# A change to a kernel

A Trainium2 kernel in raw Bass. Each change is traced through the code before it is run; then its result is given, and at the end why.

## The inputs

From the reference program:

~~~python
D_MODEL = 2048
BATCH = 1
SEQ = 256
DEPTH = 1
D_MIX = D_MODEL
D_CONF = D_MIX // 2
D_SC = D_MIX - D_CONF
CONF_KERNEL = 31
SC_KERNEL = 3
D_IN_PROJ = 2 * D_CONF + 3 * D_SC
PEER_HEADS = 8
N_KEYS = 128
N_EXPERTS = N_KEYS * N_KEYS
D_KEY = 256
D_HALF = D_KEY // 2
TOPK_HALF = 16
TOPK = 16
TOKEN_BLOCK = 128
LN_EPS = 1e-5
DEEPNORM_ALPHA = (2.0 * DEPTH) ** 0.25
DEEPNORM_BETA = (8.0 * DEPTH) ** -0.25
kernel_name = 'hybrid_conformer_shortconv_peer_layer'
_drawn_inputs = setup_inputs
def setup_inputs(seed: int = 0) -> dict:
    key = jax.random.key(seed)
    ks = jax.random.split(key, 20)
    f32 = jnp.float32
    L = DEPTH
    def nrm(k, shape, scale):
        return jax.random.normal(k, shape, f32) * scale
    return {
        'x': jax.random.normal(ks[0], (BATCH, SEQ, D_MODEL), f32),
        'w_in': nrm(ks[1], (L, D_MODEL, D_IN_PROJ), D_MODEL ** -0.5),
        'b_in': nrm(ks[2], (L, D_IN_PROJ), 0.02),
        'conf_conv_w': nrm(ks[3], (L, CONF_KERNEL, D_CONF), CONF_KERNEL ** -0.5),
        'conf_conv_b': nrm(ks[4], (L, D_CONF), 0.02),
        'conf_ln_g': 1.0 + nrm(ks[5], (L, D_CONF), 0.02),
        'conf_ln_b': nrm(ks[6], (L, D_CONF), 0.02),
        'sc_conv_w': nrm(ks[7], (L, SC_KERNEL, D_SC), SC_KERNEL ** -0.5),
        'sc_conv_b': nrm(ks[8], (L, D_SC), 0.02),
        'w_out': nrm(ks[9], (L, D_MIX, D_MODEL), D_MIX ** -0.5 * DEEPNORM_BETA),
        'b_out': nrm(ks[10], (L, D_MODEL), 0.02),
        'ln1_g': 1.0 + nrm(ks[11], (L, D_MODEL), 0.02),
        'ln1_b': nrm(ks[12], (L, D_MODEL), 0.02),
        'w_q': nrm(ks[13], (L, D_MODEL, PEER_HEADS * D_KEY), D_MODEL ** -0.5),
        'sub_keys': nrm(ks[14], (L, PEER_HEADS, 2, N_KEYS, D_HALF), D_HALF ** -0.5),
        'peer_u': nrm(ks[15], (L, N_EXPERTS, D_MODEL), D_MODEL ** -0.5),
        'peer_v': nrm(ks[16], (L, N_EXPERTS, D_MODEL), DEEPNORM_BETA),
        'ln2_g': 1.0 + nrm(ks[17], (L, D_MODEL), 0.02),
        'ln2_b': nrm(ks[18], (L, D_MODEL), 0.02),
    }
def setup_inputs(seed=0):
    import zlib
    import numpy as np
    out = dict(_drawn_inputs(seed))
    spreads = {}
    factors = {'conf_ln_g': 2.901, 'conf_ln_b': 3.508, 'sc_conv_b': 2.734, 'ln2_g': 2.826, 'ln2_b': 2.842}
    for name, (base, spread) in spreads.items():
        noise = np.random.default_rng([zlib.crc32(name.encode()), seed]).standard_normal(out[name].shape)
        drawn = base * np.exp(spread * noise) if base else spread * noise
        out[name] = __import__('jax').numpy.asarray(drawn.astype(out[name].dtype))
    for name, factor in factors.items():
        out[name] = (out[name] * factor).astype(out[name].dtype)
    return out
~~~

## The kernel

This version passes the check below. Parts that the changes do not touch are left out, as marked.

~~~python
import concourse.bass as bass
from concourse import mybir
from contextlib import ExitStack
P = 128
T = 256
TB = T // P
D = 2048
KT = D // P
HALF = KT // 2
CONF_TILES = 8
SC_TILES = 8
TAPS = 31
SC_TAPS = 3
HEADS = 8
TOPK = 16
N_KEYS = 128
DCH = 512
NCH = D // DCH
GROUP = 4
GROUPS = N_KEYS // GROUP
QUARTER = 32
GROUPS_Q = QUARTER // GROUP
BATCH = 8
PARTS = 2
LOWER = 2.0 ** 11
EXPONENT = 0x7F800000
FRACTION = 0x007FFFFF
ONE = 0x3F800000
ALPHA = 2.0 ** 0.25
EPS = 1e-5
RAW = 4
SPLIT = 4
LEAD = 3
HLEAD = LEAD + 1
AHEAD = 6
UP_FIRST = 8
UP_LOOPS = 8
U_CONF = 0
U_SC = U_CONF + 2 * 2 * CONF_TILES
U_OUT = U_SC + 3 * 2 * SC_TILES
U_Q = U_OUT + NCH * HALF
U_PRE = U_Q + 2 * 2 * HEADS
U_MAIN = U_PRE + AHEAD * GROUP * 2
STEP = 4
GSTEP = GROUP * STEP
U_TAIL = U_MAIN + (GROUPS - AHEAD) * GSTEP
U_END = U_TAIL + AHEAD * 2 * GROUP
X1_ORDER = [(0, 0), (0, 1), (0, 2), (1, 0), (1, 1), (0, 3), (1, 2), (1, 3)]
X1_HALF = 5
LN2_VECTOR = [(0, 0), (0, 1), (1, 0), (1, 1), (1, 2)]
LN2_POOL = [(0, 3), (0, 2), (1, 3)]
PC_B = 0
PC_CW = PC_B + 2 * CONF_TILES + 3 * SC_TILES
PC_CB = PC_CW + CONF_TILES * TAPS
PC_LG = PC_CB + CONF_TILES
PC_LB = PC_LG + CONF_TILES
PC_SW = PC_LB + CONF_TILES
PC_SB = PC_SW + SC_TILES * SC_TAPS
PC_END = PC_SB + SC_TILES
def build(nc, x_t, x_nat, w_in, w_out, w_q, u_w, v_w, params, sub_keys, b_out, ln1_g, ln1_b, ln2_g, ln2_b, out):
    f32 = mybir.dt.float32
    f32r = mybir.dt.float32r
    bf16 = mybir.dt.bfloat16
    f16 = mybir.dt.float16
    u32 = mybir.dt.uint32
    ALU = mybir.AluOpType
    ACT = mybir.ActivationFunctionType
    AX = mybir.AxisListType
    ds = bass.ds
    ctx = ExitStack()
    with ctx:
        def sb(name, shape, dt, where=ctx):
            return where.enter_context(nc.sbuf_tensor(name, shape, dt))
        def sem(name):
            return ctx.enter_context(nc.semaphore(name))
        raw = sb("raw", [P, RAW, HALF * P], f32)
        w_hi = [sb(f"w_hi{i}", [P, HALF * P], f32r) for i in range(SPLIT)]
        w_lo = [sb(f"w_lo{i}", [P, HALF * P], f32r) for i in range(SPLIT)]
        xt_hi = sb("xt_hi", [P, KT, T], f32r)
        xt_lo = sb("xt_lo", [P, KT, T], f32r)
        acc = sb("acc", [P, TB, D], f32)
        iota = sb("iota", [P, P], f32)
        iota_t = sb("iota_t", [P, P, BATCH], f16)
        ident = sb("ident", [P, P], f32)
        stats = sb("stats", [P, TB, NCH, 6], f32)
        mv = sb("mv", [P, TB, 2], f32)
        rstd = sb("rstd", [P, TB, 1], f32)
        neg_mean = sb("neg_mean", [P, TB, 1], f32)
        early = ExitStack()
# ... lines 90 to 143 left out
        bank = [ctx.enter_context(nc.psum_tensor(f"bank{i}", [P, DCH], f32)) for i in range(8)]
        y_banks = [[bank[6], bank[7]], [bank[4], bank[5]], [bank[1], bank[3]], [bank[0], bank[2]]]
        def x1_bank(b, d):
            return bank[d if b else NCH + d]
        USED0, GLU0, S0, TAPS0, SC0, GATES0 = 1, 2, 2, 1, 1, 2
        raw_in = [sem(f"raw_in{i}") for i in range(RAW)]
        hi_done = sem("hi_done")
        lo_done = [sem(f"lo_done{i}") for i in range(SPLIT)]
        used = sem("used")
        xt_in = [sem(f"xt_in{i}") for i in range(4)]
# ... lines 154 to 191 left out
        s_ready = sem("s_ready")
        rt = sem("rt")
        rt_exp_in = sem("rt_exp_in")
        rt_exp = sem("rt_exp")
        sel_done = sem("sel_done")
        sel_tr = sem("sel_tr")
        tabs_copied = sem("tabs_copied")
        tabs_done = sem("tabs_done")
        gelu_done = sem("gelu_done")
        oh_first = sem("oh_first")
        oh_chain = sem("oh_chain")
        oh1_first = sem("oh1_first")
        oh_done = sem("oh_done")
        g_done = sem("g_done")
        gates_up = sem("gates_up")
        gates_done = sem("gates_done")
        cf_done = sem("cf_done")
        chi_done = sem("chi_done")
        clo_done = sem("clo_done")
        acc_done = sem("acc_done")
        ln2_in = sem("ln2_in")
        ln2_rstd = sem("ln2_rstd")
        neg_done = sem("neg_done")
        normed = sem("normed")
        pool_ln = sem("pool_ln")
        fin = sem("fin")
        fin_pool = sem("fin_pool")
        y0_done = sem("y0_done")
        v0_done = sem("v0_done")
        out_done = sem("out_done")
        block = ctx.enter_context(nc.Block())
        PER_HEAD = 2 * 11 + 2 + 12
        def batches(g, j):
            if isinstance(g, int) and g == 0:
                for r in range(2):
                    n = 2 * j + r
                    yield n + T // BATCH, QUARTER, QUARTER, BATCH * n, n % 2
            else:
                q = (g + 1) // GROUPS_Q + 1
                n = GROUP * ((g + 1) % GROUPS_Q) + j
                yield GROUP * (g + 1) + j + T // BATCH, QUARTER * q, QUARTER * (q % 2), BATCH * n, j % 2
        def wait_lo(engine, u, slot_u):
            slot = slot_u % SPLIT
            engine.wait_ge(lo_done[slot], u - slot + SPLIT)
        def vector_takes(u):
            if U_Q <= u < U_PRE + 2 * UP_FIRST:
                return u % SPLIT == 0 and u != U_Q
            return u % 2 == 0
        @block.sync
        def _(sp):
            def load(slot, src, u=None):
                if u is not None:
                    wait_lo(sp, u - RAW, slot)
                sp.dma_start(raw[:, slot, :], src).then_inc(raw_in[slot], 16)
            def load_x(c):
                sp.dma_start(xt_raw[:, 4 * c:4 * c + 4, :], x_t[:, 4 * c:4 * c + 4, :]).then_inc(xt_in[c], 16)
            load(0, w_in[0])
            load_x(0)
            load_x(1)
            load(1, w_in[1])
            load_x(2)
            load_x(3)
            load(2, w_in[2])
            load(3, w_in[3])
            def stream(src, base, first, end):
                with sp.Fori(first // RAW, end // RAW) as i:
                    for s in range(RAW):
                        load(s, src[RAW * i + s], base + RAW * i + s)
            stream(w_in, 0, RAW, 4 * RAW)
            sp.dma_start(acc[:, :, :], x_nat.rearrange("(b p) d -> p b d", p=P)).then_inc(xn_in, 16)
            stream(w_in, 0, 4 * RAW, 7 * RAW)
            sp.dma_start(bo[:, :], b_out.to_broadcast([P, D])).then_inc(bo_in, 16)
            stream(w_in, 0, 7 * RAW, 10 * RAW)
            sp.dma_start(keys[:, :], sub_keys).then_inc(keys_in, 16)
            stream(w_in, 0, 10 * RAW, U_OUT)
            stream(w_out, U_OUT, 0, U_Q - U_OUT)
            for dst, src in ((ln_g, ln1_g), (ln_b, ln1_b)):
                sp.dma_start(dst, src.to_broadcast([P, D])).then_inc(ln1_in, 16)
            stream(w_q, U_Q, 0, U_PRE - U_Q)
            stream(u_w, U_PRE, 0, U_MAIN - U_PRE)
            with sp.Fori(0, (U_TAIL - U_MAIN) // STEP) as i:
                for s in range(STEP):
                    load(s, v_w[2 * i + s] if s < 2 else u_w[2 * AHEAD * GROUP + 2 * i + s - 2],
                         U_MAIN + STEP * i + s)
            with sp.Fori(0, (U_END - U_TAIL) // RAW) as i:
                for s in range(RAW):
                    load(s, v_w[2 * GROUP * (GROUPS - AHEAD) + RAW * i + s], U_TAIL + RAW * i + s)
            sp.wait_ge(cf_done, 24 * GROUP)
            for dst, src in ((ln2g, ln2_g), (ln2b, ln2_b)):
                sp.dma_start(dst, src.to_broadcast([P, D])).then_inc(ln2_in, 16)
            for n, (b, d) in enumerate(LN2_VECTOR):
                sp.wait_ge(fin, n + 1)
                sp.dma_start(out[b * P:(b + 1) * P, d * DCH:(d + 1) * DCH],
                             acc[:, b, d * DCH:(d + 1) * DCH]).then_inc(out_done, 16)
            sp.wait_ge(out_done, 16 * NCH * TB)
        @block.gpsimd
        def _(pool):
            nc.gpsimd.iota(iota[:, :], [[1, P]], base=0, channel_multiplier=0,
                           allow_small_or_imprecise_dtypes=True).then_inc(iota_done, 1)
            pool.wait_ge(iota_done, 1)
            nc.gpsimd.tensor_copy(iota_t[:, :, :], iota[:, :].unsqueeze(2).to_broadcast([P, P, BATCH]))\
                .then_inc(iota_done, 1)
            nc.gpsimd.memset(ident[:, :], 0.0).then_inc(pool_done, 1)
            nc.gpsimd.memset(ones[:, :], 1.0 / (CONF_TILES * P)).then_inc(pool_done, 1)
            nc.gpsimd.memset(apad[:, :, 0:TAPS - 1], 0.0).then_inc(pool_done, 1)
            nc.gpsimd.memset(scpad[:, 0:SC_TAPS - 1], 0.0).then_inc(pool_done, 1)
            pool.wait_ge(pool_done, 4)
            nc.gpsimd.affine_select(out=ident[:, :], in_=ident[:, :], compare_op=ALU.not_equal, fill=1.0,
                                    base=0, pattern=[[-1, P]], channel_multiplier=1).then_inc(pool_done, 1)
            def stream_rest(first, end):
                assert first % RAW == 0 and end % RAW == 0
                with pool.Fori(first // RAW, end // RAW) as i:
                    for s in range(RAW):
                        if not vector_takes(end - RAW + s):
                            pool.wait_ge(hi_done, RAW * i + s + 1)
                            nc.gpsimd.tensor_tensor(w_lo[s][:, :], raw[:, s, :], w_hi[s][:, :].bitcast(f32),
                                                    ALU.subtract).then_inc(lo_done[s], SPLIT)
            stream_rest(0, U_Q)
            pool.wait_ge(hi_done, U_Q + 1)
            nc.gpsimd.tensor_tensor(w_lo[0][:, :], raw[:, 0, :], w_hi[0][:, :].bitcast(f32),
                                    ALU.subtract).then_inc(lo_done[0], SPLIT)
            stream_rest(U_Q, U_PRE + 2 * UP_FIRST)
            stream_rest(U_PRE + 2 * UP_FIRST, U_END)
            pool.wait_ge(ln2_in, 32)
            for n, (b, d) in enumerate(LN2_POOL):
                sl = slice(d * DCH, (d + 1) * DCH)
                pool.wait_ge(normed, 2 * n + 2)
                nc.gpsimd.tensor_tensor(acc[:, b, sl], acc[:, b, sl], ln2g[:, sl], ALU.mult).then_inc(pool_ln, 1)
                pool.wait_ge(pool_ln, n + 1)
                nc.gpsimd.tensor_tensor(acc[:, b, sl], acc[:, b, sl], ln2b[:, sl], ALU.add).then_inc(fin_pool, 1)
        @block.scalar
        def _(act):
            def hi(u, slot_u):
                act.wait_ge(raw_in[slot_u % RAW], 16 // RAW * (u - slot_u % RAW) + 16)
                if not isinstance(u, int) or u >= SPLIT:
                    act.wait_ge(used, USED0 + u - (SPLIT - 1))
                nc.scalar.activation(w_hi[slot_u % SPLIT][:, :], raw[:, slot_u % RAW, :], ACT.Copy).then_inc(hi_done, 1)
            def x_hi(c):
                act.wait_ge(xt_in[c], 16)
                nc.scalar.activation(xt_hi[:, 4 * c:4 * c + 4, :], xt_raw[:, 4 * c:4 * c + 4, :],
                                     ACT.Copy).then_inc(xhi_done, 1)
            hi(0, 0)
            act.dma_start(prm[:, :], params).then_inc(prm_in, 16)
            x_hi(0)
            x_hi(1)
            hi(1, 1)
            x_hi(2)
            x_hi(3)
            hi(2, 2)
            hi(3, 3)
            act.wait_ge(prm_in, 16)
            with act.Fori(0, CONF_TILES // 2) as i:
                for b in range(2):
                    u = U_CONF + 8 * i + 4 * b
                    t = 2 * i + b
                    for s in range(3):
                        hi(u + HLEAD + s, U_CONF + 4 * b + HLEAD + s)
                    act.wait_ge(used, USED0 + u + 4)
                    act.wait_ge(glu_done, GLU0 + t - 1)
                    nc.scalar.activation(sig[:, b, :], bank[2 + b][:, 0:T], ACT.Sigmoid,
                                         bias=prm[:, ds(PC_B + 2 * t + 1, 1)]).then_inc(sig_done, 1)
                    hi(u + HLEAD + 3, U_CONF + 4 * b + HLEAD + 3)
            for s in range(2):
# ... lines 355 to 370 left out
            def stream_hi(first, n):
                for u in range(first, first + n):
                    hi(u, u)
            o = U_OUT + HLEAD
            stream_hi(o + 2, 7)
            act.wait_ge(cen_done, 1)
# ... lines 377 to 402 left out
            with act.Fori(0, HEADS // 2) as i:
                for b in range(4):
                    u = U_Q + 8 * i + 2 * b
                    t = 4 * i + b
                    hi(u + HLEAD, U_Q + 2 * b + HLEAD)
                    act.wait_ge(used, USED0 + u + 2)
                    act.wait_ge(s_ready, SC0 + t)
                    nc.scalar.activation(q_t[b % 2][:, :], bank[b % 2][:, 0:T], ACT.Copy).then_inc(qt_done, 1)
                    hi(u + HLEAD + 1, U_Q + 2 * b + HLEAD + 1)
            def gelu(c, bank_no, u_next, again=True):
                act.wait_ge(used, USED0 + u_next)
                if again:
                    act.wait_ge(clo_done, c - AHEAD * GROUP + 1)
                nc.scalar.activation(stash[:, ds(c % (AHEAD * GROUP), 1), :].rearrange("p a t -> p (a t)"),
                                     bank[bank_no][:, 0:T], ACT.Gelu).then_inc(gelu_done, 1)
            def gates_out(m, slot, t0, b):
                act.wait_ge(g_done, m + 1)
                nc.scalar.activation(gates[:, ds(slot, QUARTER), ds(t0, BATCH)].rearrange("p e t -> p t e"),
                                     bank[2 + b][:, :].rearrange("p (t w e) -> p t w e", w=2, e=QUARTER)[:, :, 0, :],
                                     ACT.Copy).then_inc(gates_up, 1)
            def coef_hi(c, r, j):
                act.wait_ge(cf_done, c + 1)
                nc.scalar.activation(c_hi[r][:, j, :],
                                     stash[:, ds(c % (AHEAD * GROUP), 1), :].rearrange("p a t -> p (a t)"),
                                     ACT.Copy).then_inc(chi_done, 1)
# ... lines 428 to 438 left out
            def up_pair(i, last):
                u = U_PRE + 2 * UP_FIRST + 4 * i + HLEAD
                ur = U_PRE + 2 * UP_FIRST + HLEAD
                for n in range(4):
                    m = 4 * i + n
                    if not (last and n == 3):
                        gates_out(m, 0, BATCH * m, n % 2)
                    if last and n == 2:
# ... lines 447 to 452 left out
            with act.Fori(0, UP_LOOPS - 1) as i:
                up_pair(i, False)
            up_pair(UP_LOOPS - 1, True)
            def group(g, par, ups, builds):
                for j in range(GROUP):
                    if ups:
                        u, ur = U_MAIN + GSTEP * g + STEP * j, U_MAIN + STEP * j
                    else:
                        u, ur = U_TAIL + 2 * GROUP * (g - GROUPS + AHEAD) + 2 * j, U_TAIL + 2 * j
                    if not (isinstance(g, int) and g == GROUPS - 1):
                        coef_hi(GROUP * (g + 1) + j, (par + 1) % 2, j)
                    n = STEP if ups else 2
                    for s in range(n):
                        if s == n - 1 and builds:
                            for m, _, slot, t0, r in batches(g, j):
                                gates_out(m, slot, t0, r)
                        if not (isinstance(u, int) and u + HLEAD + s >= U_END):
                            hi(u + HLEAD + s, ur + HLEAD + s)
                    if ups:
                        gelu(GROUP * (g + AHEAD) + j, j % 2, u + STEP)
            group(0, 0, True, True)
            with act.Fori(0, 11) as p:
                for b in range(2):
                    group(2 * p + 1 + b, 1 + b, True, True)
            for g in range(23, GROUPS - AHEAD):
                group(g, g % 2, True, False)
            with act.Fori((GROUPS - AHEAD) // 2, GROUPS // 2 - 1) as p:
                for b in range(2):
                    group(2 * p + b, b, False, False)
            for g in range(GROUPS - 2, GROUPS):
                group(g, g % 2, False, False)
            n_normed = 0
            for b in range(TB):
                act.wait_ge(ln_var, TB + b + 1)
                nc.scalar.activation(rstd[:, b, :], mv[:, b, 1:2], ACT.Sqrt).then_inc(ln_std, 1)
                nc.scalar.activation(neg_mean[:, b, :], mv[:, b, 0:1], ACT.Copy, scale=-1.0).then_inc(neg_done, 1)
                act.wait_ge(neg_done, b + 1)
                mine = [d for block, d in LN2_POOL if block == b]
                for d in mine:
                    nc.scalar.activation(acc[:, b, d * DCH:(d + 1) * DCH], acc[:, b, d * DCH:(d + 1) * DCH],
                                         ACT.Identity, bias=neg_mean[:, b, :]).then_inc(normed, 1)
                    n_normed += 1
                    act.wait_ge(ln2_rstd, b + 1)
                    act.wait_ge(normed, n_normed)
                    nc.scalar.activation(acc[:, b, d * DCH:(d + 1) * DCH], acc[:, b, d * DCH:(d + 1) * DCH],
                                         ACT.Copy, scale=rstd[:, b, :]).then_inc(normed, 1)
                    n_normed += 1
            for n, (b, d) in enumerate(LN2_POOL):
                act.wait_ge(fin_pool, n + 1)
                act.dma_start(out[b * P:(b + 1) * P, d * DCH:(d + 1) * DCH],
                              acc[:, b, d * DCH:(d + 1) * DCH]).then_inc(out_done, 16)
        @block.vector
        def _(dve):
            tt = nc.vector.tensor_tensor
            ts = nc.vector.tensor_scalar
            stt = nc.vector.scalar_tensor_tensor
            def lo(u, slot_u):
                if vector_takes(slot_u):
                    dve.wait_ge(hi_done, u + 1)
                    tt(w_lo[slot_u % SPLIT][:, :], raw[:, slot_u % RAW, :], w_hi[slot_u % SPLIT][:, :].bitcast(f32),
                       ALU.subtract).then_inc(lo_done[slot_u % SPLIT], SPLIT)
            def stream_lo(first, n):
                for u in range(first, first + n):
                    lo(u, u)
            credits = ((used, USED0), (glu_done, GLU0), (s_done, S0), (taps_done, TAPS0), (s_ready, SC0),
                       (gates_done, GATES0))
            for n, (credit, count) in enumerate(credits):
                nc.vector.memset(stats[:, 0, 0, n:n + 1], 0.0).then_inc(credit, count)
            def x_lo(c):
                dve.wait_ge(xhi_done, c + 1)
                tt(xt_lo[:, 4 * c:4 * c + 4, :], xt_raw[:, 4 * c:4 * c + 4, :],
                   xt_hi[:, 4 * c:4 * c + 4, :].bitcast(f32), ALU.subtract).then_inc(xlo_done, 1)
            lo(0, 0)
            for c in range(4):
                x_lo(c)
            lo(2, 2)
            dve.wait_ge(prm_in, 16)
            dve.wait_ge(pool_done, 5)
            def tap(t, k, first_wait):
                a = apad[:, ds(t, 1), k:k + T]
                w = prm[:, ds(PC_CW + TAPS * t + k, 1)]
                s = cacc[:, k % 2, ds(t, 1), :]
                dve.wait_ge(taps_done, TAPS0 + first_wait)
                if k == 0:
                    i = ts(s, a, w, prm[:, ds(PC_CB + t, 1)], ALU.mult, ALU.add)
                elif k == 1:
                    i = ts(s, a, w, None, ALU.mult)
                else:
                    i = stt(s, a, w, s, ALU.mult, ALU.add)
                i.then_inc(taps_done, 1)
            chain = [0]
            def link(ins):
                chain[0] += 1
                ins.then_inc(ln_chain, 1)
                return chain[0]
            def chunk(b, d):
                return acc[:, b, d * DCH:(d + 1) * DCH]
            def add_chunk(b, d, psum):
                return link(tt(chunk(b, d), psum[:, :], chunk(b, d), ALU.add))
            def chunk_stats(b, d, added):
                dve.wait_ge(ln_chain, added)
                return link(nc.vector.bn_stats(stats[:, b, d, :], chunk(b, d)))
            def moments(b):
                dve.wait_ge(ln_chain, chain[0])
                dve.wait_ge(ln_chain, link(nc.vector.bn_aggr(mv[:, b, :],
                                                             stats[:, b, :, :].rearrange("p c s -> p (c s)"))))
                nc.vector.tensor_scalar_add(mv[:, b, 1:2], mv[:, b, 1:2], EPS).then_inc(ln_var, 1)
            def inverse(b, count):
                dve.wait_ge(ln_std, count)
                return link(nc.vector.reciprocal(rstd[:, b, :], rstd[:, b, :]))
            def centre(b, d, g):
                return link(stt(chunk(b, d), chunk(b, d), mv[:, b, 0:1], g[:, d * DCH:(d + 1) * DCH],
                                ALU.subtract, ALU.mult))
            def scale(b, d, b_, needs, done):
                dve.wait_ge(ln_chain, needs)
                stt(chunk(b, d), chunk(b, d), rstd[:, b, :], b_[:, d * DCH:(d + 1) * DCH],
                    ALU.mult, ALU.add).then_inc(done, 1)
            def x1_lo(n):
                b, d = X1_ORDER[n]
                dve.wait_ge(x1hi_done, n + 1)
                tt(xt_lo[:, 4 * d:4 * d + 4, b * P:(b + 1) * P], x1_bank(b, d)[:, :].rearrange("p (k t) -> p k t", t=P),
                   xt_hi[:, 4 * d:4 * d + 4, b * P:(b + 1) * P].bitcast(f32), ALU.subtract).then_inc(x1lo_done, 1)
            H1 = 14
            stream_lo(U_CONF + LEAD, 4)
            with dve.Fori(0, CONF_TILES // 2) as i:
                for b in range(2):
                    u = U_CONF + 8 * i + 4 * (b + 1) + LEAD
                    t = 2 * i + b
                    dve.wait_ge(sig_done, t + 1)
# ... lines 582 to 584 left out
                    for s in range(4):
                        for k in range(H1 * s // 4, H1 * (s + 1) // 4):
                            tap(t, k, H1 * t + max(k - 1, 0))
                        lo(u + s, U_CONF + 4 * (b + 1) + LEAD + s)
            dve.wait_ge(xn_in, 16)
            dve.wait_ge(bo_in, 16)
            for b in range(TB):
                stt(acc[:, b, :], acc[:, b, :], ALPHA, bo[:, :], ALU.mult, ALU.add).then_inc(xres_done, 1)
                stream_lo(U_SC + LEAD + 4 + b, 1)
            T1 = H1 * CONF_TILES
            H2 = TAPS - H1
            LO_AT = (1, 4, 7, 10, 13, H2 - 1)
            MIX_AT = 9
            with dve.Fori(0, SC_TILES // 4) as i:
                for b in range(4):
                    u = U_SC + 24 * i + 6 * (b + 1) + LEAD
                    t = 4 * i + b
                    col = PC_B + 2 * CONF_TILES + 3 * t
                    def short_conv(step):
                        if step == 0:
                            return stt(scpad[:, 2:2 + T], bank[b % 2][:, 0:T], prm[:, ds(col, 1)], hval[:, b % 2, :],
                                       ALU.add, ALU.mult)
                        if step == 1:
                            return ts(sct[:, 0, :], scpad[:, 0:T], prm[:, ds(PC_SW + 3 * t, 1)],
                                      prm[:, ds(PC_SB + t, 1)], ALU.mult, ALU.add)
                        if step < 4:
                            tap_no = step - 1
                            return stt(sct[:, (step + 1) % 2, :], scpad[:, tap_no:tap_no + T],
                                       prm[:, ds(PC_SW + 3 * t + tap_no, 1)], sct[:, step % 2, :], ALU.mult, ALU.add)
                        return stt(smix[:, :], bank[4 + b % 2][:, 0:T], prm[:, ds(col + 2, 1)], sct[:, 0, :],
                                   ALU.add, ALU.mult)
                    dve.wait_ge(h_done, t + 1)
                    for k in range(H2):
# ... lines 618 to 622 left out
                        if k in LO_AT:
                            s = LO_AT.index(k)
                            lo(u + s, U_SC + 6 * (b + 1) + LEAD + s)
                        if k == MIX_AT:
                            dve.wait_ge(s_hi_done, t + 1)
                            tt(mix_lo[:, ds(CONF_TILES + t, 1), :].rearrange("p a t -> p (a t)"), smix[:, :],
                               mix_hi[:, ds(CONF_TILES + t, 1), :].bitcast(f32).rearrange("p a t -> p (a t)"),
                               ALU.subtract).then_inc(s_done, 1)
            o = U_OUT + LEAD
            dve.wait_ge(taps_done, TAPS0 + T1 + H2 * CONF_TILES)
            tt(cacc[:, 0, :, :], cacc[:, 0, :, :], cacc[:, 1, :, :], ALU.add).then_inc(cconv_done, 1)
            dve.wait_ge(cconv_done, 1)
            def sum_tiles(src, done):
                n = CONF_TILES // 2
                tt(cacc[:, 1, 0:n, :], cacc[:, src, 0:n, :], cacc[:, src, n:2 * n, :], ALU.add).then_inc(done, 1)
                for k in range(1, 3):
                    n //= 2
                    dve.wait_ge(done, k)
                    tt(cacc[:, 1, 0:n, :], cacc[:, 1, 0:n, :], cacc[:, 1, n:2 * n, :], ALU.add).then_inc(done, 1)
# ... lines 642 to 644 left out
            tt(cacc[:, 0, :, :], cacc[:, 0, :, :], bank[0][:, 0:T].unsqueeze(1).to_broadcast([P, CONF_TILES, T]),
               ALU.subtract).then_inc(cen_done, 1)
            dve.wait_ge(sq_done, 1)
            sum_tiles(1, sqsum_done)
# ... lines 649 to 660 left out
            for h in range(2):
                dve.wait_ge(a_hi_done, h + 1)
                tt(mix_lo[:, 4 * h:4 * h + 4, :], cacc[:, 1, 4 * h:4 * h + 4, :],
                   mix_hi[:, 4 * h:4 * h + 4, :].bitcast(f32), ALU.subtract).then_inc(a_lo_done, 1)
                stream_lo(o + 14 + h, 1)
            lo_next = o + 16
            dve.wait_ge(xres_done, 2)
            for d in range(NCH - 1):
                stream_lo(lo_next, o + 21 + 4 * d - lo_next)
                lo_next = o + 21 + 4 * d
                dve.wait_ge(used, USED0 + U_OUT + 4 * (NCH + d + 1))
                added = [add_chunk(b, d, y_banks[d][b]) for b in range(TB)]
                for b in range(TB):
                    chunk_stats(b, d, added[b])
            stream_lo(lo_next, U_Q + LEAD - lo_next)
            d = NCH - 1
            dve.wait_ge(y0_done, 1)
# ... lines 678 to 686 left out
            scale(0, 2, ln_b, c02, x1_done)
            dve.wait_ge(used, USED0 + U_Q)
            chunk_stats(1, d, add_chunk(1, d, y_banks[d][1]))
            moments(1)
# ... lines 691 to 707 left out
            NEG = -3.0e38
            def top16(src, rest, v, idx, first):
# ... lines 710 to 717 left out
                for n, step in enumerate(steps):
                    for b in range(TB):
                        if needs[n] is not None:
                            dve.wait_ge(rt, first + 2 * needs[n] + b + 1)
                            dve.nop(nofuse=True)
                        step(b).then_inc(rt, 1)
            dve.wait_ge(iota_done, 2)
            dve.wait_ge(x1lo_done, 8)
            stream_lo(U_Q + LEAD, 6 - LEAD)
            nc.vector.tensor_copy(iota16[:, :, :], iota[:, 0:TOPK].unsqueeze(2).to_broadcast([P, TOPK, TOPK]))\
                .then_inc(iota_done, 1)
            nc.vector.memset(ssum[:, :, :], 0.0).then_inc(rt, PER_HEAD)
            with dve.Fori(0, HEADS // 2) as i:
                for b4 in range(4):
# ... lines 732 to 734 left out
                    dve.wait_ge(s_ready, SC0 + t + 1)
                    dve.nop(nofuse=True)
                    top16(lambda b: bank[2 + b4 % 2][:, b * P:(b + 1) * P],
                          lambda b: srest[:, b, :],
                          lambda b, e: hv[b4 % 2][:, b, 8 * e:8 * e + 8],
                          lambda b, e: hidx[b4 % 2][:, b, 8 * e:8 * e + 8], r0)
                    lo(U_Q + 8 * i + 2 * b4 + 6, U_Q + 2 * b4 + 6)
                    dve.wait_ge(rt, r0 + 10)
                    nc.vector.tensor_copy(hidx_f[:, :, ds(t, 1), :].rearrange("p b a k -> p b (a k)"),
                                          hidx[b4 % 2][:, :, :]).then_inc(rt, 1)
                    if b4 % 2:
# ... lines 746 to 751 left out
                        dve.wait_ge(rt, r1 + 2)
                        dve.nop(nofuse=True)
                        top16(lambda b: cand[:, b, :, :].rearrange("p a k -> p (a k)"),
                              lambda b: crest[:, b, :],
# ... lines 756 to 762 left out
            R = [PER_HEAD * (HEADS + 1)]
            def link_rt(ins):
                R[0] += 1
                ins.then_inc(rt, 1)
            lo_units = [u for u in range(U_PRE + 5, U_PRE + 2 * UP_FIRST + LEAD) if vector_takes(u)]
            def lo_next_unit():
                u = lo_units.pop(0)
                lo(u, u)
            dve.wait_ge(rt, R[0])
            tt(sel[:, 2], tv[:, :, :, :], tv[:, :, :, 0:1].to_broadcast([P, TB, HEADS, TOPK]),
               ALU.subtract).then_inc(rt_exp_in, 1)
            link_rt(nc.vector.tensor_single_scalar(tab_u[:, 0], tci[:, :, :, :], 4, ALU.logical_shift_right))
            link_rt(nc.vector.tensor_single_scalar(tab_u[:, 1], tci[:, :, :, :], 15, ALU.bitwise_and))
# ... lines 776 to 780 left out
            def matches(n):
                half, b = decodes[n]
                link_rt(tt(eq[n % 2][:, :, :, :], tab_f[:, half, b].unsqueeze(2).to_broadcast([P, HEADS, TOPK, TOPK]),
                        iota16[:, :, :].unsqueeze(1).to_broadcast([P, HEADS, TOPK, TOPK]), ALU.is_equal))
# ... lines 785 to 821 left out
            dve.wait_ge(tabs_done, 5)
            tt(gate_r[:, :], gate_m[:, :].bitcast(f32), gate_t[:, 0, :], ALU.subtract).then_inc(tabs_done, 1)
            dve.wait_ge(tabs_done, 6)
            nc.vector.tensor_scalar_mul(gate_t[:, 1, :], gate_r[:, :], LOWER).then_inc(tabs_done, 1)
            dve.wait_ge(tabs_done, 7)
            dve.wait_ge(tabs_copied, 2)
            def onehot2(m, key0, t0):
                if not (isinstance(m, int) and m == 0):
                    dve.wait_ge(oh_chain, m)
                tt(oh2[:, :, :], iota_t[:, ds(key0, QUARTER), :],
                   tab2[:, ds(t0, BATCH)].unsqueeze(1).to_broadcast([P, QUARTER, BATCH]), ALU.is_equal)\
                    .then_inc(oh_first, 1)
            def onehot1(m, t0, b):
                if not (isinstance(m, int) and m < 2):
                    dve.wait_ge(g_done, m - 1)
                tt(oh1[b][:, :, :], iota_t[:, :, :],
                   tab1[:, ds(t0, BATCH)].unsqueeze(1).to_broadcast([P, P, BATCH]), ALU.is_equal).then_inc(oh1_first, 1)
            def gated(m, t0, b):
                dve.wait_ge(oh1_first, m + 1)
                tt(oh1[b][:, :, :], oh1[b][:, :, :],
                   gate_p[:, ds(t0, BATCH)].unsqueeze(1).to_broadcast([P, P, BATCH]), ALU.mult).then_inc(oh_done, 1)
                dve.wait_ge(oh_first, m + 1)
                tt(oh2g[b][:, :, :, :], oh2[:, :, :].unsqueeze(1).to_broadcast([P, PARTS, QUARTER, BATCH]),
                   gate_t[:, :, ds(t0, BATCH)].unsqueeze(2).to_broadcast([P, PARTS, QUARTER, BATCH]),
                   ALU.mult).then_inc(oh_chain, 1)
            def build(m, key0, t0, b):
                onehot2(m, key0, t0)
                onehot1(m, t0, b)
                gated(m, t0, b)
            def gates_add(m, slot, t0, b):
                dve.wait_ge(gates_up, m + 1)
                sl = gates[:, ds(slot, QUARTER), ds(t0, BATCH)].rearrange("p e t -> p t e")
                stt(sl, bank[2 + b][:, :].rearrange("p (t w e) -> p t w e", w=2, e=QUARTER)[:, :, 1, :],
                    1.0 / LOWER, sl, ALU.mult, ALU.add).then_inc(gates_done, 1)
# ... lines 856 to 859 left out
            def stashed(c):
                return stash[:, ds(c % (AHEAD * GROUP), 1), :].rearrange("p a t -> p (a t)")
            def coef(c, slot, gates_needed):
                dve.wait_ge(gelu_done, c + 1)
                dve.wait_ge(gates_done, GATES0 + gates_needed)
                tt(stashed(c), stashed(c), gates[:, ds(slot, 1), :].rearrange("p a t -> p (a t)"),
                   ALU.mult).then_inc(cf_done, 1)
            def coef_lo(c, r, j):
                dve.wait_ge(chi_done, c + 1)
                tt(c_lo[r][:, j, :], stashed(c), c_hi[r][:, j, :].bitcast(f32), ALU.subtract).then_inc(clo_done, 1)
            def first_coefficients():
                for c in range(0, GROUP, 2):
                    for n in range(c, c + 2):
                        coef(n, n, T // BATCH)
                    for n in range(c, c + 2):
                        coef_lo(n, 0, n)
            def up_pair(i, last):
                u = U_PRE + 2 * UP_FIRST + 4 * i + LEAD
                ur = U_PRE + 2 * UP_FIRST + LEAD
                for n in range(2 if last else 4):
                    m = 4 * i + n
                    gates_add(m, 0, BATCH * m, n % 2)
                    build(m + 2, 0, BATCH * (m + 2), n % 2)
                    lo(u + n, ur + n)
                if last:
                    for n in range(2, 4):
                        gates_add(4 * i + n, 0, BATCH * (4 * i + n), n % 2)
                    first_coefficients()
                    for n in range(2, 4):
                        lo(u + n, ur + n)
            with dve.Fori(0, UP_LOOPS - 1) as i:
                up_pair(i, False)
            up_pair(UP_LOOPS - 1, True)
            dve.wait_ge(xres_done, 3)
            for n in range(2):
                build(T // BATCH + n, QUARTER, BATCH * n, n)
            def add_v(u_next, c, b2):
                dve.wait_ge(used, USED0 + u_next)
                for b in range(TB):
                    sl = acc[:, b, c * DCH:(c + 1) * DCH]
                    i = tt(sl, bank[4 + 2 * (b2 % 2) + b][:, :], sl, ALU.add)
                i.then_inc(acc_done, 1)
            def group(g, par, ups, builds):
                g_last = isinstance(g, int) and g == GROUPS - 1
                more = not g_last
                for j in range(GROUP):
                    if ups:
# ... lines 907 to 911 left out
                    if isinstance(g, int) and g == 0:
                        coef(c, GROUP + j, T // BATCH)
                        lo(u + LEAD, ur + LEAD)
                        coef_lo(c, 1, j)
                        for s in range(1, 3):
                            lo(u + LEAD + s, ur + LEAD + s)
                        add_v(u + 2, j, j)
                        for m, key0, slot, t0, r in turn:
                            gates_add(m, slot, t0, r)
                            if m + 2 < 2 * GROUP + T // BATCH:
                                build(m + 2, key0, t0 + 2 * BATCH, r)
                        lo(u + LEAD + 3, ur + LEAD + 3)
                        continue
                    m, key0, slot, t0, r = turn[0] if builds else (None,) * 5
                    def split(s):
                        if not (isinstance(u, int) and u + LEAD + s >= U_END):
                            lo(u + LEAD + s, ur + LEAD + s)
                    if more:
                        coef(c, GROUP * ((g + 1) % (2 * GROUPS_Q)) + j, (T // BATCH) * ((g + 1) // GROUPS_Q + 1))
# ... lines 931 to 953 left out
                    if builds:
                        gates_add(m, slot, t0, j % 2)
            group(0, 0, True, True)
            with dve.Fori(0, 11) as p:
                for b in range(2):
                    group(2 * p + 1 + b, 1 + b, True, True)
            for g in range(23, GROUPS - AHEAD):
                group(g, g % 2, True, False)
            with dve.Fori((GROUPS - AHEAD) // 2, GROUPS // 2 - 1) as p:
                for b in range(2):
# ... lines 964 to 989 left out
        def _(pe):
            mm = nc.tensor.matmul
            def stationary_unit(u, slot_u, half, dst, x_ready=None):
                wait_lo(pe, u, slot_u)
                hi_w, lo_w = w_hi[slot_u % SPLIT], w_lo[slot_u % SPLIT]
                for k in range(HALF):
                    kk = HALF * half + k
# ... lines 997 to 1022 left out
            def out_units(u0, k0, d, first, last):
                whole = not (last and d == NCH - 1)
                for n, blocks in [(n, [0, 1]) for n in range(4)] if whole else [(n, [b]) for b in (0, 1) for n in range(4)]:
                    wait_lo(pe, u0 + n, u0 + n)
                    hi_w, lo_w = w_hi[(u0 + n) % SPLIT], w_lo[(u0 + n) % SPLIT]
                    for k in range(2):
                        kk = k0 + 2 * n + k
                        if u0 < U_OUT + 4:
                            pe.wait_ge(s_done, S0 + kk - CONF_TILES + 1)
                        if u0 == U_OUT + 4 * NCH and k == 0:
                            pe.wait_ge(a_lo_done, n // 2 + 1)
                        st, en = first and n == 0 and k == 0, last and n == 3 and k == 1
# ... lines 1035 to 1045 left out
            for d in range(2):
                out_units(U_OUT + 4 * d, CONF_TILES, d, True, False)
            pe.wait_ge(csum_done, 3)
            mm(bank[0][:, 0:T], ones[:, :], cacc[:, 1, 0, :], start=True, stop=True).then_inc(mean_done, 1)
            out_units(U_OUT + 8, CONF_TILES, 2, True, False)
            pe.wait_ge(sqsum_done, 3)
            mm(bank[2][:, 0:T], ones[:, :], cacc[:, 1, 0, :], start=True, stop=True).then_inc(var_done, 1)
            pe.wait_ge(veps_done, 1)
            out_units(U_OUT + 12, CONF_TILES, 3, True, False)
            for d in range(NCH):
                out_units(U_OUT + 16 + 4 * d, 0, d, False, True)
            pe.wait_ge(pool_done, 5)
            def transpose_x1(n):
                b, d = X1_ORDER[n]
                pe.wait_ge(x1_done, n + 1)
                for k in range(4):
                    i = nc.tensor.transpose(x1_bank(b, d)[:, k * P:(k + 1) * P],
                                            acc[:, b, d * DCH + k * P:d * DCH + (k + 1) * P], ident[:, :])
                i.then_inc(x1_tr, 1)
# ... lines 1065 to 1067 left out
            def scores(t, b4, h_pair):
                pe.wait_ge(qt_done, t + 1)
                pe.wait_ge(rt, PER_HEAD * (2 * h_pair + b4 // 2) + 11 * (b4 % 2) + 6)
                for b in range(TB):
                    i = mm(bank[2 + b4 % 2][:, b * P:(b + 1) * P], q_t[b4 % 2][:, b * P:(b + 1) * P],
                           keys[:, ds(N_KEYS * t, N_KEYS)], start=True, stop=True)
                i.then_inc(s_ready, 1)
            def q_tiles(i, last):
                for b4 in range(4):
                    n = 2 * b4
                    stationary_unit(U_Q + 8 * i + n + 1, U_Q + n + 1, 1, bank[b4 % 2][:, 0:T])
                    if not (last and b4 == 3):
                        stationary_unit(U_Q + 8 * i + n + 2, U_Q + n + 2, 0, bank[(b4 + 1) % 2][:, 0:T])
                    scores(4 * i + b4, b4, i)
            pe.wait_ge(x1lo_done, X1_HALF)
            stationary_unit(U_Q, U_Q, 0, bank[0][:, 0:T])
            for n in range(X1_HALF, TB * NCH):
                transpose_x1(n)
            pe.wait_ge(x1lo_done, 8)
            with pe.Fori(0, HEADS // 2 - 1) as i:
                q_tiles(i, False)
            q_tiles(HEADS // 2 - 1, True)
            def up(c, c_ring, u, ur, between=None):
                if not (isinstance(c, int) and c < 2):
                    pe.wait_ge(gelu_done, c - 1)
                for h in range(2):
                    stationary_unit(u + h, ur + h, h, bank[c_ring % 2][:, 0:T])
                    if h == 0 and between:
                        between()
            def transpose_selections():
                pe.wait_ge(sel_done, 1)
                for w in range(3):
                    for b in range(TB):
                        i = nc.tensor.transpose(bank[4 + w][:, b * P:(b + 1) * P],
                                                sel[:, w, b].rearrange("p h k -> p (h k)"), ident[:, :])
                i.then_inc(sel_tr, 1)
            for c in range(UP_FIRST):
                up(c, c, U_PRE + 2 * c, U_PRE + 2 * c, transpose_selections if c == UP_FIRST - 1 else None)
            def gate_batch(m, b):
                pe.wait_ge(oh_done, m + 1)
                pe.wait_ge(oh_chain, m + 1)
                if not (isinstance(m, int) and m < 2):
                    pe.wait_ge(gates_done, GATES0 + m - 1)
                for t in range(BATCH):
                    i = mm(bank[2 + b][:, 2 * t * QUARTER:2 * (t + 1) * QUARTER], oh1[b][:, :, t],
                           oh2g[b][:, :, :, t].rearrange("p w e -> p (w e)"), start=True, stop=True)
                i.then_inc(g_done, 1)
            def up_pair(i, last):
                for b in range(2):
                    m = 4 * i + 2 * b
                    u, ur = U_PRE + 2 * UP_FIRST + 4 * i + 2 * b, U_PRE + 2 * UP_FIRST + 2 * b
                    gate_batch(m, 0)
                    if last and b:
                        gate_batch(m + 1, 1)
                        up(UP_FIRST + 2 * i + b, b, u, ur)
                    else:
                        up(UP_FIRST + 2 * i + b, b, u, ur, lambda: gate_batch(m + 1, 1))
            with pe.Fori(0, UP_LOOPS - 1) as i:
                up_pair(i, False)
            up_pair(UP_LOOPS - 1, True)
            def down(n, par, j, u, ur, free):
                if free:
                    pe.wait_ge(acc_done, n - 1)
                last = isinstance(n, int) and n == GROUPS * GROUP - 1
                for h, blocks in ((0, [0]), (1, [0]), (0, [1]), (1, [1])) if last else ((0, [0, 1]), (1, [0, 1])):
                    wait_lo(pe, u + h, ur + h)
                    if j == 0:
                        pe.wait_ge(clo_done, n + 2 * h + 2)
                    hi_w, lo_w = w_hi[(ur + h) % SPLIT], w_lo[(ur + h) % SPLIT]
                    for e in range(2):
                        w1, w2 = hi_w[:, e * DCH:(e + 1) * DCH], lo_w[:, e * DCH:(e + 1) * DCH]
# ... lines 1139 to 1149 left out
            def group(g, par, ups, builds):
                first = isinstance(g, int) and g == 0
                for j in range(GROUP):
                    if ups:
                        u, ur = U_MAIN + GSTEP * g + STEP * j, U_MAIN + STEP * j
                    else:
                        u, ur = U_TAIL + 2 * GROUP * (g - GROUPS + AHEAD) + 2 * j, U_TAIL + 2 * j
                    down(GROUP * g + j, par % 2, j, u, ur, not (first and j < 2))
                    turn = list(batches(g, j)) if builds else []
                    if len(turn) == 2:
                        gate_batch(turn[0][0], turn[0][4])
                    if ups:
                        up(GROUP * (g + AHEAD) + j, j, u + 2, ur + 2,
                           (lambda: gate_batch(turn[-1][0], turn[-1][4])) if builds else None)
            group(0, 0, True, True)
            with pe.Fori(0, 11) as p:
                for b in range(2):
                    group(2 * p + 1 + b, 1 + b, True, True)
            for g in range(23, GROUPS - AHEAD):
                group(g, g % 2, True, False)
            with pe.Fori((GROUPS - AHEAD) // 2, GROUPS // 2 - 1) as p:
                for b in range(2):
# ... lines 1172 to 1174 left out
_OUT_SHAPE = (1, T, D)
def kernel(**inputs):
# ... lines 1177 to 1183 left out
    def stationary_units(w):
        n = w.shape[1] // P
        return w.reshape(2, HALF, P, n, P).transpose(3, 0, 2, 1, 4)
# ... lines 1187 to 1212 left out
    for name, value in laid.items():
        value = _np.ascontiguousarray(value)
        arrays[f"in_{name}_dram"] = value
        args.append(nc.dram_tensor(f"in_{name}_dram", value.shape, _mybir.dt.from_np(value.dtype),
                                   kind="ExternalInput").ap())
    args.append(nc.dram_tensor("out_dram", _OUT_SHAPE[1:], _mybir.dt.float32, kind="ExternalOutput").ap())
# ... lines 1219 to 1222 left out
~~~

## The check

Each version is built for the chip and then run in the instruction-level simulator with its race detector on. The run must end, and the outputs must be finite and agree with the reference within bounds. A version can fail by a data race, a semaphore race, a deadlock, NaN or inf, wrong values, a read of memory that it has not written, or a refusal by the build. The simulator fills memory that was never written with NaN and refuses most reads of bytes that still belong to an earlier tile. The race detector takes semaphore waits and drains, with what follows from them, as order. Queue order serves between TensorE's matmuls and transposes, except in the row-tile case below; on another engine it does not order a compute instruction's write after an earlier compute instruction's read, whatever the distance. It also counts as data races, when nothing orders them, two engines on one PSUM bank and 32-partition quadrant, reads included; two matmuls from different row tiles of one tiling mode into one bank and quadrant; and two Pool instructions in which different Q7 cores both read or both write the same 16 partitions, the cores being counted from each operand's start partition. A wait on an engine's compute instruction covers its earlier compute instructions. Most reads of SBUF or PSUM bytes last written under another tensor's name are refused, padding included.

## Change 1, to the kernel above

~~~diff
--- before.py
+++ after.py
@@ -41,6 +41,7 @@
 U_Q = U_OUT + NCH * HALF
 U_PRE = U_Q + 2 * 2 * HEADS
 U_MAIN = U_PRE + AHEAD * GROUP * 2
+U_CONV = U_OUT + LEAD + 6
 STEP = 4
 GSTEP = GROUP * STEP
 U_TAIL = U_MAIN + (GROUPS - AHEAD) * GSTEP
@@ -234,6 +235,8 @@
             slot = slot_u % SPLIT
             engine.wait_ge(lo_done[slot], u - slot + SPLIT)
         def vector_takes(u):
+            if u < U_CONV:
+                return True
             if U_Q <= u < U_PRE + 2 * UP_FIRST:
                 return u % SPLIT == 0 and u != U_Q
             return u % 2 == 0
@@ -306,7 +309,14 @@
                             pool.wait_ge(hi_done, RAW * i + s + 1)
                             nc.gpsimd.tensor_tensor(w_lo[s][:, :], raw[:, s, :], w_hi[s][:, :].bitcast(f32),
                                                     ALU.subtract).then_inc(lo_done[s], SPLIT)
-            stream_rest(0, U_Q)
+            first_loop = -(-U_CONV // RAW) * RAW
+            for u in range(U_CONV, first_loop):
+                if not vector_takes(u):
+                    pool.wait_ge(hi_done, u + 1)
+                    nc.gpsimd.tensor_tensor(w_lo[u % SPLIT][:, :], raw[:, u % RAW, :],
+                                            w_hi[u % SPLIT][:, :].bitcast(f32),
+                                            ALU.subtract).then_inc(lo_done[u % SPLIT], SPLIT)
+            stream_rest(first_loop, U_Q)
             pool.wait_ge(hi_done, U_Q + 1)
             nc.gpsimd.tensor_tensor(w_lo[0][:, :], raw[:, 0, :], w_hi[0][:, :].bitcast(f32),
                                     ALU.subtract).then_inc(lo_done[0], SPLIT)
~~~

### Trace

1. The hunks in order.
   - Constants: adds `U_CONV = U_OUT + LEAD + 6`.
   - `vector_takes(u)`: returns True for every `u < U_CONV`. This decides which engine writes `w_lo[slot]` and increments `lo_done[slot]`.
   - Pool stream: `stream_rest(0, U_Q)` is replaced by a Python loop over `U_CONV..first_loop-1` and `stream_rest(first_loop, U_Q)`. It touches `raw`, `w_hi`, `w_lo`, `hi_done` and `lo_done`.

2. Numbers: U_SC = 32, U_OUT = 32 + 48 = 80, U_Q = 112, U_PRE = 144, U_CONV = 80 + 3 + 6 = 89. `first_loop` = 92. The Python loop covers 89, 90, 91; 89 and 91 go to Pool and 90 to Vector. `stream_rest(92, 112)` runs i = 23..27, and its assertion holds (92 and 112 are multiples of 4). It tests `vector_takes(108 + s)`, so slots 1 and 3 stay with Pool as before. Pool therefore writes nothing for units 0 to 88.

3. Does the slot argument of Vector's dynamic loops agree with the real unit at the boundary? The conformer loop passes slot_u = 4(b+1)+3+s, at most 14, so True. The short-conv loop passes 32+6(b+1)+3+s, at most 64, so True. Its last real unit is 32+24+24+3+5 = 88. Units 89 and up belong to the later code, where even units below U_Q are Vector's. The upper boundary is consistent. The calls for 89 onward start in lines partly left out.

4. Can the hand-over on slot 1 (unit 85 by Vector, unit 89 by Pool) let two increments meet one wait? Pool's 89 waits `hi_done` ≥ 90. `hi(89)` waits `raw_in[1]` for load 89, and that load waits `wait_lo(sp, 85, 1)`, that is `lo_done[1]` ≥ 85-1+4 = 88. Vector's increment for 85 thus precedes Pool's for 89, provided every earlier unit of slot 1 was counted. That proviso needs a check of the first units.

5. Who produces each unit from 0 up, now that Pool produces none of them? Vector's opening lines are printed without a gap: `lo(0, 0)`, four `x_lo(c)`, `lo(2, 2)`, waits on `prm_in` and `pool_done`, definitions, then `stream_lo(U_CONF + LEAD, 4)`, which is units 3, 4, 5, 6. Unit 3 was formerly skipped by `vector_takes` and is now executed. Unit 1 has no call at all. Formerly Pool's `stream_rest(0, U_Q)` did it at i = 0, s = 1. Now neither engine does `w_lo[1]` for unit 1.

6. Could unit 5's increment stand in for the missing one, making this a wrong value instead of a stop? Units 1 and 5 share slot 1.
   - Sync's first `stream` trip has i = 1. `load(1, w_in[5], 5)` calls `wait_lo(sp, 1, 1)`, which waits `lo_done[1]` ≥ 1-1+4 = 4.
   - `lo_done[1]` is 0, as nothing has incremented it. Vector's next slot-1 call is `lo(5, 5)`, waiting `hi_done` ≥ 6.
   - Scalar's `hi` calls go in unit order, so the sixth increment is `hi(5)`. It waits `raw_in[1]` ≥ 4·(5-1)+16 = 32. The only slot-1 load so far, `load(1, w_in[1])`, gave 16; the other 16 come from the blocked load of unit 5.
   - Hence Sync waits for Vector, Vector for Scalar, Scalar for Sync. The circle stands on printed lines alone.

7. Can another increment of `lo_done[1]` break the circle? Pool's first is for unit 89 and waits `hi_done` ≥ 90, far beyond 5. Vector's left-out lines in the conformer loop follow `stream_lo(3, 4)` in its queue, and VectorE is strict FIFO per the Trainium skill's TensorE page. So none arrives. TensorE joins the stop as well: `wait_lo(pe, 1, 1)` in `stationary_unit` wants `lo_done[1]` ≥ 4, and `hi(5)` also wants `used` ≥ 1+5-3 = 3, which needs unit 1 consumed. The rest of `stationary_unit` is partly left out and is not needed.

8. Do the units before the stop run clean? `lo(3)` waits `hi_done` ≥ 4, and `hi(3)` has no `used` wait. `lo(4)` waits the fifth activation, whose load waited `lo_done[0]` ≥ 4 from `lo(0)`. These are fp32 SBUF subtractions of the same form as Vector's even units, so the operands are legal. Unwritten `w_lo[1]` is not read, as its reader waits first.

9. Forecast: the hand-over at 89 is sound, but unit 1 has lost its producer. The stop at unit 5 is certain on every schedule, with no earlier race or bad read found. The version is expected to hang.

Verdict before the run: it deadlocks (chance of passing: 2 in 100).

### Result

The version deadlocked.

~~~text
DeadlockException: Deadlock detected!
simulate(): machine quiescent with 5 timeline(s) still parked — deadlock:
  Core 0: ACT waits for SP, SP waits for PL, PL waits for ACT.
  The program has branches, so an instruction said to be still to come may never run.
  Core 0: ACT is stuck at I-571 (RegisterAlu, just before kernel.py:338): raw_in1 (Sem101) is 16 and must be >= 32. SP I-80 (DMACopy, kernel.py:248) would add 16, but comes 1 instruction after I-11889, where SP is stuck; 8 more instructions would add to it.
  Core 0: SP is stuck at I-11889 (FusedRegOps, just before kernel.py:248): lo_done1 (Sem106) is 0 and must be >= 4. PL I-458 (TensorTensor, kernel.py:316) would add 4, but comes 1 instruction after I-457, where PL is stuck; 12 more instructions would add to it.
  Core 0: PL is stuck at I-457 (EventSemaphore, just before kernel.py:316): hi_done (Sem104) is 5 and must be >= 90. ACT I-568 (Activation, kernel.py:338) adds 1 on each pass of its loop, and ACT is stuck in that loop at I-571; 219 more instructions would add to it.
  Core 0: DVE is stuck at I-2485 (EventSemaphore, just before kernel.py:522): hi_done (Sem104) is 5 and must be >= 6. ACT I-568 (Activation, kernel.py:338) adds 1 on each pass of its loop, and ACT is stuck in that loop at I-571; 219 more instructions would add to it.
  Core 0: PE is stuck at I-6691 (EventSemaphore, just before kernel.py:1011): lo_done1 (Sem106) is 0 and must be >= 4. PL I-458 (TensorTensor, kernel.py:316) would add 4, but comes 1 instruction after I-457, where PL is stuck; 12 more instructions would add to it.
~~~

## Trying a fix

Steps 5 and 6 found this fault. The message's `lo_done1` at 0 is the missing unit 1 subtraction, `raw_in1` at 16 of 32 is the blocked load of unit 5, and `hi_done` at 5 holds Vector at `lo(5, 5)`; Pool's 90 belongs to unit 89.

~~~diff
--- before.py
+++ after.py
@@ -536,4 +536,5 @@
             for c in range(4):
                 x_lo(c)
+            lo(1, 1)
             lo(2, 2)
             dve.wait_ge(prm_in, 16)
~~~

`lo(1, 1)` waits `hi_done` ≥ 2, which Scalar reaches without Vector, then raises `lo_done[1]` to 4 and frees Sync and TensorE. Vector's calls now cover 0 to 88 once each: 0 to 6, 7 to 38, 39, 40, 41 to 88. The risk is a second circle: in the short-conv loop odd units now stop Vector earlier, such as at k = 7, and Scalar's order there is left out. It is likely compatible, so a pass is expected. Chance of passing: 85 in 100.

The patched version passed the check.

The pass confirms that unit 1 had lost its producer and that no second circle follows in the short-conv loop, a point on which the forecast had to guess, as Scalar's lines there are left out. The patch cures the fault: `lo(1, 1)` does the missing subtraction and adds its increment, and every part of the change stays. The patched version was not run on a chip.

## Why change 1 failed

The rule is in the code: each reuse of a slot waits, through `wait_lo`, for the earlier unit's increment of `lo_done`, so every unit needs exactly one producer. Before the change `vector_takes` was false for odd slots there, and Pool's `stream_rest(0, U_Q)` supplied unit 1. These are plain semaphore waits, and the Trainium skill's page on debugging hangs lists unsatisfiable waits as a cause, so a chip would hang too (not run).

The trace in hindsight. The forecast was right, and for the real cause. Step 5 decided it by listing Vector's opening calls and finding none for unit 1; step 6 carried it to the stop. Step 6's ring goes through Vector and the message's through Pool, because Pool's unit 89 is the next add that the message names; both engines are parked as the trace says. Step 7's remark that `used` ≥ 3 needs unit 1 consumed rests partly on left-out lines of `stationary_unit` and was not needed. The doubt of step 4 about the hand-over at unit 89 is settled for the check: the patched version keeps that hand-over and passes.

To carry over. When a predicate moves work units from one engine's generic loop to another engine's hand-placed calls, list the receiving engine's calls unit by unit from the first one, prologue included, and confirm that every unit has exactly one producer.
